# A change to a kernel

A Trainium2 kernel in raw Bass. Each change is traced through the code before it is run; then its result is given, and at the end why.

## The inputs

From the reference program:

~~~python
D_MODEL = 2048
BATCH = 1
SEQ = 256
DEPTH = 2
HEAD_DIM = 128
DN_HEADS = 6
DN_CONV = 4
DN_CHUNK = 64
POOL_WINDOWS = (2, 4, 8, 16)
POOL_GROUPS = 4
POOL_GROUP_DIM = 128
SWA_HEADS = 6
SWA_KV_HEADS = 2
SWA_WINDOW = 128
SWA_BLOCK = 128
ROPE_THETA = 10000.0
D_FF = 5632
FFN_CONV = 3
NORM_EPS = 1e-6
DN_W = DN_HEADS * HEAD_DIM
POOL_W = POOL_GROUPS * POOL_GROUP_DIM
SWA_W = SWA_HEADS * HEAD_DIM
SWA_KV_W = SWA_KV_HEADS * HEAD_DIM
MIX_W = DN_W + POOL_W + SWA_W
IN_SIZES = (3 * DN_W, DN_W, DN_HEADS, DN_HEADS, POOL_W, SWA_W, SWA_KV_W, SWA_KV_W)
IN_W = int(sum(IN_SIZES))
IN_OFFSETS = tuple(int(v) for v in np.cumsum(IN_SIZES)[:-1])
kernel_name = "hybrid_parallel_heads_deltanet_pool_swa"
_drawn_inputs = setup_inputs
def setup_inputs(seed: int = 0) -> dict:
    key = jax.random.key(seed)
    ks = jax.random.split(key, 24)
    f32 = jnp.float32
    def nrm(k, shape, scale):
        return jax.random.normal(k, shape, f32) * scale
    def gain(k, shape):
        return 1.0 + 0.02 * jax.random.normal(k, shape, f32)
    x = jax.random.normal(ks[0], (BATCH, SEQ, D_MODEL), f32)
    offs = jax.random.randint(ks[1], (BATCH, 1), 0, 1024)
    positions = (offs + jnp.arange(SEQ)[None, :]).astype(jnp.int32)
    dt = jnp.exp(jax.random.uniform(ks[2], (DEPTH, DN_HEADS), f32, math.log(1e-3), math.log(1e-1)))
    return {
        "x": x,
        "positions": positions,
        "norm_mix_pre": gain(ks[3], (DEPTH, D_MODEL)),
        "w_in": nrm(ks[4], (DEPTH, D_MODEL, IN_W), D_MODEL ** -0.5),
        "dn_conv_w": nrm(ks[5], (DEPTH, DN_CONV, 3 * DN_W), DN_CONV ** -0.5),
        "dn_a_log": jnp.log(jax.random.uniform(ks[6], (DEPTH, DN_HEADS), f32, 1.0, 16.0)),
        "dn_dt_bias": dt + jnp.log(-jnp.expm1(-dt)),
        "dn_norm_w": gain(ks[7], (DEPTH, HEAD_DIM)),
        "pool_w": nrm(ks[8], (DEPTH, POOL_GROUPS, POOL_GROUP_DIM, POOL_GROUP_DIM), POOL_GROUP_DIM ** -0.5),
        "pool_scale": gain(ks[9], (DEPTH, POOL_W)),
        "swa_sinks": nrm(ks[10], (DEPTH, SWA_HEADS), 1.0),
        "w_out": nrm(ks[11], (DEPTH, MIX_W, D_MODEL), MIX_W ** -0.5),
        "norm_mix_post": gain(ks[12], (DEPTH, D_MODEL)),
        "norm_ffn_pre": gain(ks[13], (DEPTH, D_MODEL)),
        "ffn_w_up": nrm(ks[14], (DEPTH, D_MODEL, 2 * D_FF), D_MODEL ** -0.5),
        "ffn_conv_w": nrm(ks[15], (DEPTH, FFN_CONV, 2 * D_FF), FFN_CONV ** -0.5),
        "ffn_conv_b": nrm(ks[16], (DEPTH, 2 * D_FF), 0.01),
        "ffn_w_down": nrm(ks[17], (DEPTH, D_FF, D_MODEL), D_FF ** -0.5),
        "norm_ffn_post": gain(ks[18], (DEPTH, D_MODEL)),
    }
def setup_inputs(seed=0):
    import zlib
    import numpy as np
    out = dict(_drawn_inputs(seed))
    spreads = {}
    factors = {'dn_norm_w': 3.948, 'pool_scale': 3.342, 'ffn_conv_b': 4.825, 'norm_ffn_post': 3.385}
    for name, (base, spread) in spreads.items():
        noise = np.random.default_rng([zlib.crc32(name.encode()), seed]).standard_normal(out[name].shape)
        drawn = base * np.exp(spread * noise) if base else spread * noise
        out[name] = jnp.asarray(drawn.astype(out[name].dtype))
    for name, factor in factors.items():
        out[name] = (out[name] * factor).astype(out[name].dtype)
    return out
~~~

## The kernel

This version passes the check below. Parts that the changes do not touch are left out, as marked.

~~~python
from contextlib import ExitStack
import concourse.bass as bass
import itertools
import numpy as np
from concourse import mybir
F32 = mybir.dt.float32
F32R = mybir.dt.float32r
I32 = mybir.dt.int32
ALU = mybir.AluOpType
ACT = mybir.ActivationFunctionType
AX = mybir.AxisListType
P = 128
D = 2048
T = 256
# ... lines 15 to 19 left out
DN_TILES = 3 * DN_H
DN_TAPS = 4
CH = 64
# ... lines 23 to 47 left out
HEAD = [(COL_SK, 40), (COL_SV, 42), (COL_SQ, 0), (COL_SQ + 256, 2), (COL_SQ + 512, 4)]
# ... lines 49 to 64 left out
TURNED = tuple([(a, 0), (b, 0)] + [(bank, n) for bank in rest for n in range(2)]
# ... lines 66 to 68 left out
FILL_FULL = dict(turned=8, normed=2, products=2, n_turned=1, residual=(1, 1, 1, 1, 1), step=(1, 1, 1, 1, 2), uw=2,
                 states=(0.5, 0.5, 0.5, 0.5), steps=(0.5, 0.5, 0.5), out=2.5, end=0)
FILL_LAST = dict(turned=7, normed=2, products=2, n_turned=1, residual=(1, 1, 1, 1, 1), step=(1, 1, 1, 1, 1), uw=2,
# ... lines 72 to 74 left out
R_PRE, R_FFN, R_DNC, R_PS = 0, KT, 2 * KT, 2 * KT + DN_TAPS * DN_TILES
R_DNW = R_PS + NPOOL
R_ONE = R_DNW + 1
R_FC = R_ONE
R_FB = R_FC + FFN_TAPS * 2 * FT
R_ALL = R_FB + 2 * FT
FROWS = R_ALL - R_ONE
# ... lines 82 to 91 stand in the diff
    same = (i // CH) == (j // CH)
# ... lines 93 to 99 stand in the diff
    c[:, C_SWA + P:C_SWA + 2 * P] = np.where(j > i, 0, far)
    c[:, C_SWA + 2 * P:C_SWA + 3 * P] = np.where(j <= i, 0, far)
    for g, w in enumerate(WINDOWS):
        c[:, C_COR + 16 * g:C_COR + 16 * (g + 1)] = w / np.minimum(np.arange(16) + 1, w)
    freq = (1.0 / np.float32(10000.0) ** (np.arange(0, HD, 2, dtype=np.float32) / np.float32(HD))).astype(np.float32)
    c[:, C_INVF] = np.concatenate([freq, freq])
    c[:, C_SGN] = np.where(np.arange(P) < HD // 2, 1, -1)
    return c
def trunk(nc, a, out):
    with ExitStack() as ctx:
# ... lines 110 to 112 left out
        def sem(name):
            if name not in used:
                used[name] = ctx.enter_context(nc.semaphore(name))
            return used[name]
# ... lines 117 to 128 left out
        scr = sb("scratch", [P, 18, 512])
        const = sb("const", [P, C_ALL])
# ... lines 131 to 140 left out
        vec = sb("vec", [P, 11, 4])
        soft = sb("soft", [P, 4, REP, 2])
        mhalf = sb("mhalf", [P, 16])
        inv_rms = sb("inv_rms", [P, T])
        scaled = sb("scaled", [P, 2, 2, T])
        gate_half = scaled[:, 0, 0, :]
        ps = ctx.enter_context(nc.psum_tensor("ps", [P, 8, 512], F32))
# ... lines 148 to 154 stand in the diff
        w_post = scr[:, 8:12, :]
        squares = scr[:, 12:16, :]
        y_ab = scr[:, 16:18, :].rearrange("p a (b n) -> p a b n", b=2)
        half = scr[:, 0:2, :].rearrange("p a (b n) -> p a b n", b=2)
        summed = scr[:, 2:4, :].rearrange("p a (b n) -> p a b n", b=2)
        (q_s, k_s, v_s, z_s, attn, _, _, kbeg, kdec, vb, pw, resid, u_m, e1, e2, vs, gb, eg_row) = (
            scr[:, i, :] for i in range(18))
        inv, o_m, low_m = v_s, e1, e1
# ... lines 163 to 171 stand in the diff
            return flat_scr.rearrange("p (h b n) -> p h b n", h=2, n=CH)[:, :, 0:3:2, :]
        def halves(ap):
            return ap.rearrange("p (m c n) -> p m c n", m=4, c=2)
        def state_bank(c):
            return 2 if c else 6
        rope_x, roped = scr[:, 0:2, :].rearrange("p a (b n) -> p (a b) n", n=T), scr[:, 2:4, :].rearrange("p a (b n) -> p (a b) n", n=T)
# ... lines 178 to 184 left out
        def mats(ap):
            return ap.rearrange("p (m n) -> p m n", m=4)
        def over(vec4):
            return vec4.unsqueeze(2).broadcast_to([P, 4, P])
# ... lines 189 to 196 left out
        def at(l):
            return slice(l, l + 1)
# ... lines 199 to 211 left out
        def hold(eng, s, value):
            eng.wait_ge(s, value)
            eng.sem_inc(sem("passed"), 1)
# ... lines 215 to 236 left out
        def gates_act(act, l):
# ... lines 238 to 242 left out
            act.activation(heads_all[:, l, 0, :], heads_all[:, l, 0, :], ACT.Exp)
            act.drain()
            act.activation(gtmp[:, 1], gtmp[:, 1], ACT.Ln, bias=1.0).then_inc(sem("gate_ln"), 1)
        def decays_act(act, l):
            act.wait_ge(sem("gate_sums"), l + 1)
            act.activation(gate[:, 3], gate[:, 1], ACT.Exp)
            act.activation(gate[:, 4], gtmp[:, 3], ACT.Exp)
            act.activation(gate[:, 5:7].rearrange("p v h t -> p (v h t)"), ps[:, 7, 24:48],
                           ACT.Exp).then_inc(sem("gate_exp"), 1)
        def swa_act(act, l, kv, more, last, begin):
            v = l * SWA_KV + kv + 1
            act.wait_ge(sem("v_turned"), v)
            act.activation(v_tok, ps[:, 2, 0:T], ACT.Copy).then_inc(sem("v_tok_ready"), 1)
# ... lines 256 to 258 left out
            for i in range(REP):
                for b in range(2):
                    pr = prob[:, i, 0:P] if b == 0 else prob[:, i, P:3 * P]
                    act.activation(pr, pr, ACT.Exp, bias=soft[:, 1, i, b:b + 1],
                                   accum_out=soft[:, 3, i, b:b + 1])
            act.activation(soft[:, 2], soft[:, 2], ACT.Exp).then_inc(sem("exps_done"), 1)
            more(1, 2, 3)
            act.wait_ge(sem("p_turned"), v)
            for i in range(REP):
                ins = act.activation(prob_t[:, i, :], ps[:, 5 + i, 0:3 * P], ACT.Copy)
# ... lines 269 to 274 left out
        def pool_act(act, l):
            act.wait_ge(sem("pool_mixed"), l + 1)
            for g in range(NPOOL):
                ins = act.activation(act_t[:, T_POOL + g, :], ps[:, 3 + 3 * (g // 2), (g % 2) * T:(g % 2 + 1) * T],
                                     ACT.Copy, scale=par_all[:, l, R_PS + g:R_PS + g + 1])
            ins.then_inc(sem("pool_out"), 1)
        def silu_qkv(act, l, g, ahead=0, parts=(0, 1, 2)):
            bufs = ((0, T_QKV), (1, T_QKV + DN_H), (2, T_QKV + 2 * DN_H))
            hold(act, sem("dn_tapped"), l * 9 + 3 * g + (3 * ahead + parts[-1] + 1))
# ... lines 284 to 287 left out
        def delta_act(act, l, g, more, begin, ahead, last=False):
# ... lines 289 to 291 left out
            act.activation(e2, ps[:, 3, :], ACT.Square).then_inc(sem("k_squared"), 1)
            for c in range(2):
                act.activation(halves(e1)[:, :, 1 - c, :], halves(q_s)[:, :, c, :],
                               ACT.Square).then_inc(sem("q_squared"), 1)
            act.wait_ge(sem("delta_out"), v)
            hold(act, sem("evacuated"), l * A_PAIRS + 4 * g + (P_GROUP + 4 + 2))
            act.activation(z_s, act_t[:, bass.ds(2 * g + T_Z, 2), :].rearrange("p a n -> p (a n)"),
                           ACT.Silu).then_inc(sem("dn_silued"), 1)
            act.preload_act_table_set("exp_and_others")
# ... lines 301 to 316 stand in the diff
            begin(1)
            more(11)
            act.wait_ge(sem("uw_done"), v)
            act.activation(u_m, ps[:, 5, :], ACT.Copy).then_inc(sem("u_copied"), 1)
            if not last:
                act.preload_act_table_set("silu_and_others")
            act.wait_ge(sem("attn_ready"), v)
# ... lines 324 to 328 left out
            for c in range(2):
                r = slice(CH * (1 - c), CH * (2 - c))
                act.activation(e2[r, :], ps[r, state_bank(c), :], ACT.Square).then_inc(sem("o_squared"), 1)
            for c in range(2):
                r = slice(CH * (1 - c), CH * (2 - c))
                act.activation(o_m[r, :], ps[r, state_bank(c), :], ACT.Copy).then_inc(sem("o_copied"), 1)
            more(14, 15)
        def gate_x_dve(dve, l):
            dve.drain()
            dve.tensor_tensor(gtmp[:, 0], ba[:, :, DN_H:NBA].rearrange("p t h -> p h t"),
                              heads_all[:, l, 1, :].unsqueeze(2).broadcast_to([P, DN_H, TT]), ALU.add)
            dve.drain().then_inc(sem("gate_x"), 1)
        def gates_dve(dve, l):
# ... lines 342 to 344 left out
            dve.tensor_scalar(gtmp[:, 2], gtmp[:, 2], 1.0, None, ALU.add)
            dve.drain()
            dve.tensor_tensor(gtmp[:, 0], gtmp[:, 0], gtmp[:, 1], ALU.add)
            dve.reciprocal(gate[:, 2], gtmp[:, 2])
            dve.drain()
            dve.scalar_tensor_tensor(gate[:, 0], gtmp[:, 0], -1.0,
                                     heads_all[:, l, 0, :].unsqueeze(2).broadcast_to([P, DN_H, TT]), ALU.mult, ALU.mult)
            dve.drain().then_inc(sem("gate_g_ready"), 1)
        def decays_dve(dve, l):
# ... lines 354 to 356 left out
            dve.tensor_tensor(gtmp[:, 3].rearrange("p h t -> p (h t)"), ps[:, 7, 12:24],
                              gate[:, 1].rearrange("p h t -> p (h t)"), ALU.subtract)
            dve.drain().then_inc(sem("gate_sums"), 1)
        def rope_dve(dve, l, kv):
# ... lines 361 to 363 left out
            for src, c0, n in ((q3, 0, 3), (k1, 3, 1)):
                for to, of in ((0, 64), (64, 0)):
                    dve.tensor_tensor(rope_x[to:to + 64, c0:c0 + n, :], src[of:of + 64],
                                      sin_t[of:of + 64, :].unsqueeze(1).broadcast_to([64, n, T]), ALU.mult)
                dve.tensor_tensor(roped[:, c0:c0 + n, :], src, cos_t[:].unsqueeze(1).broadcast_to([P, n, T]),
                                  ALU.mult)
            dve.drain()
            dve.tensor_tensor(roped, roped, rope_x, ALU.add).then_inc(sem("roped"), 1)
        def swa_dve(dve, l, kv, more, finish, taps):
# ... lines 373 to 381 left out
            sinks = heads_all[:, l, 2, 3 * kv:3 * kv + 3].unsqueeze(2).broadcast_to([P, REP, 2])
# ... lines 383 to 385 left out
            dve.tensor_tensor(soft[:, 2], sinks, soft[:, 0], ALU.subtract)
# ... lines 387 to 390 left out
            dve.tensor_tensor(soft[:, 3], soft[:, 3], soft[:, 2], ALU.add)
# ... lines 392 to 394 left out
            for b, sl in ((0, slice(0, P)), (1, slice(P, 3 * P))):
                n = P * (b + 1)
                dve.tensor_tensor(prob[:, :, sl], prob[:, :, sl],
                                  soft[:, 3, :, b].unsqueeze(2).broadcast_to([P, REP, n]), ALU.mult)
# ... lines 399 to 411 left out
        def delta_dve(dve, l, g, more, finish, taps, windowed=None, second=3):
# ... lines 413 to 417 left out
            G, GC, BETA, EG, KD = (gate_g[:, i, :] for i in range(5))
            dve.tensor_copy(mats(gb), over(G)).then_inc(sem("g_spread"), 1)
            dve.wait_ge(sem("k_squared"), v)
            dve.tensor_reduce(vec[:, 1, :], mats(e2), AX.X, ALU.add)
            dve.tensor_tensor(vec[:, 6, :], BETA, EG, ALU.mult)
            dve.drain()
            dve.tensor_scalar(vec[:, 1, :], vec[:, 1, :], EPS, None, ALU.add)
            dve.drain().then_inc(sem("k_ms"), 1)
            more(0)
            dve.tensor_tensor(mats(kdec), mats(ps[:, 3, :]), over(KD), ALU.mult)
            dve.wait_ge(sem("k_rs"), v)
            dve.tensor_tensor(vec[:, 2, :], vec[:, 3, :], vec[:, 3, :], ALU.mult)
            dve.tensor_tensor(vec[:, 7, :], BETA, vec[:, 3, :], ALU.mult)
            dve.drain()
            dve.tensor_tensor(vec[:, 6, :], vec[:, 6, :], vec[:, 2, :], ALU.mult)
            dve.scalar_tensor_tensor(vec[:, 10, :], BETA, -1.0, vec[:, 2, :], ALU.mult, ALU.mult)
            dve.drain()
            dve.tensor_tensor(mats(kbeg), mats(ps[:, 3, :]), over(vec[:, 6, :]), ALU.mult)
            dve.wait_ge(sem("kv_turned"), 2 * v)
            dve.tensor_tensor(mats(vb), mats(ps[:, 4, :]), over(vec[:, 7, :]), ALU.mult)
# ... lines 438 to 465 stand in the diff
                more(4 + k)
# ... lines 467 to 480 stand in the diff
            taps(1)
            dve.memset(state, 0.0)
            more(10)
            dve.wait_ge(sem("w_done"), v)
            for c in range(2):
                dve.tensor_copy(w_of[:, :, c, :], halves(ps[:, W_BANKS[c], :])[:, :, c, :])
# ... lines 487 to 489 left out
            for n in range(4):
                t, c = n // 2, n % 2
                for h in range(2):
                    m, b = 2 * h + t, c ^ h
                    r = slice(CH * b, CH * (b + 1))
                    dve.wait_ge(sem("ws_done"), 8 * v - 7 + 2 * n + h)
                    dve.tensor_tensor(v_new[r, h * P:(h + 1) * P], mats(u_m)[r, m, :],
                                      mats(ps[r, state_bank(b), :])[:, m, :],
                                      ALU.subtract).then_inc(sem("v_new_ready"), 1)
# ... lines 499 to 504 left out
                if n < 3:
                    for h in range(2):
                        dve.wait_ge(sem("state_add"), 6 * v - 5 + 2 * n + h)
                        sh = state[:, h * P:(h + 1) * P]
                        dve.scalar_tensor_tensor(sh, sh, gate_g[:, 5 + (c ^ h), 2 * h + t:2 * h + t + 1],
                                                 ps[:, 3 + 4 * h, 0:P], ALU.mult,
                                                 ALU.add).then_inc(sem("state_ready"), 1)
# ... lines 512 to 516 left out
            dve.tensor_reduce(vec[:, 8, :], mats(e2), AX.X, ALU.add)
            dve.drain()
            dve.scalar_tensor_tensor(vec[:, 8, :], vec[:, 8, :], 1.0 / HD, vec[:, 4, :], ALU.mult, ALU.add)
# ... lines 520 to 523 left out
            dve.tensor_tensor(mats(o_m), mats(o_m), over(vec[:, 9, :]), ALU.mult).then_inc(sem("o_ready"), 1)
# ... lines 525 to 535 left out
        def gates_pe(pe, l):
            pe.wait_ge(sem("gate_g_ready"), l + 1)
            gm = gate[:, 0].rearrange("p h t -> p (h t)")
            chunk0, chunk1 = (block[:, CH * c:CH * c + 1].broadcast_to([P, P]) for c in range(2))
            for i, w in enumerate((upper, block, chunk0, chunk1)):
                ins = pe.matmul(ps[:, 7, 12 * i:12 * (i + 1)], w, gm, start=True, stop=True)
            ins.then_inc(sem("gate_summed"), 1)
        def swa_pe(pe, l, kv, more):
# ... lines 544 to 546 left out
            for t in range(TT):
                ins = pe.transpose(ps[:, 2, t * P:(t + 1) * P], act_t[:, T_SV + kv, t * P:(t + 1) * P], ident)
# ... lines 549 to 555 left out
            if kv == 0:
                hold(pe, sem("gate_exp"), l + 1)
            pe.wait_ge(sem("p_ready"), v)
            for i in range(REP):
                for b in range(3):
                    ins = pe.transpose(ps[:, 5 + i, b * P:(b + 1) * P], prob[:, i, b * P:(b + 1) * P], ident)
# ... lines 562 to 565 left out
            for i in range(REP):
                bank, c = 3 + i // 2, (i % 2) * T
                pt = prob_t[:, i, :]
                pe.matmul(ps[:, bank, c:c + P], v_tok[:, 0:P], pt[:, 0:P], start=i != 1, stop=True,
                          skip_group_check=True)
                pe.matmul(ps[:, bank, c + P:c + T], v_tok[:, 0:P], pt[:, P:2 * P], start=False, stop=False,
                          skip_group_check=True)
                ins = pe.matmul(ps[:, bank, c + P:c + T], v_tok[:, P:T], pt[:, 2 * P:3 * P], start=False,
                                stop=True, skip_group_check=True)
# ... lines 575 to 583 left out
        def delta_pe(pe, l, g, more, fill, tail=None, begin=False):
            def four(bank, w, r):
                w, r = mats(w), mats(r)
                for m in range(4):
                    ins = pe.matmul(ps[:, bank, m * P:(m + 1) * P], w[:, m, :], r[:, m, :], start=True, stop=True)
                return ins
            def diagonal(bank, w, r):
# ... lines 591 to 597 stand in the diff
                for m in range(4):
                    for c in range(2):
# ... lines 600 to 610 stand in the diff
                    ins = pe.transpose(ps[:, bank, m * P:(m + 1) * P], mats(src)[:, m, :], ident)
                return ins
            v = l * NG + g + 1
            def turn_kv(v):
                for i, src in enumerate((k_s, v_s)):
                    pe.wait_ge(sem("dn_silued"), 4 * v - 2 + i)
                    turn(3 + i, src).then_inc(sem("kv_turned"), 1)
            if begin:
                turn_kv(v)
# ... lines 620 to 648 stand in the diff
                for c in range(2):
                    r = slice(CH * c, CH * (c + 1))
                    ins = pe.matmul(ps[r, 5, m * P:(m + 1) * P], chunk(inv, c)[:, m, :], vb[r, m * P:(m + 1) * P],
                                    start=m == 0, stop=True, skip_group_check=True)
            ins.then_inc(sem("uw_done"), 1)
            more(fill["uw"])
            for n in range(4):
                t, c = n // 2, n % 2
                def rows_of(h):
                    return slice(CH * (c ^ h), CH * ((c ^ h) + 1))
                for h in range(2):
                    m, b = 2 * h + t, c ^ h
                    pe.wait_ge(sem("state_ready"), 8 * v - 7 + 2 * n + h)
                    pe.matmul(ps[:, state_bank(b), m * P:(m + 1) * P],
                              wq[:, m, 2 * b:2 * b + 2, :].rearrange("p c n -> p (c n)"),
                              state[:, h * P:(h + 1) * P], start=True, stop=False,
                              skip_group_check=True).then_inc(sem("ws_done"), 1)
                more(fill["states"][n])
                hold(pe, sem("v_new_ready"), 8 * v - 7 + 2 * n + 1)
                if n < 3:
                    for h in range(2):
                        m = 2 * h + t
                        pe.matmul(ps[:, 3 + 4 * h, 0:P], kdec[rows_of(h), m * P:(m + 1) * P],
                                  v_new[rows_of(h), h * P:(h + 1) * P],
# ... lines 673 to 680 stand in the diff
                    ins.then_inc(sem("o_done"), 1)
                if n < 3:
                    more(fill["steps"][n])
            more(fill["out"])
            pe.wait_ge(sem("o_copied"), 2 * v)
            if tail is None:
# ... lines 687 to 690 left out
            turn(7, o_m).then_inc(sem("o_turned"), 1)
            more(fill["end"])
        def param_loads(l):
# ... lines 694 to 702 left out
            rest = [(rows2[p0:p0 + r1 - r0, l, b, :], src[l, r0:r1, :])
                    for src, r0, r1, b, p0 in ((fc, 0, 128, 0, 0), (fc, 128, 256, 1, 0),
                                               (fc, 256, 264, 2, 0), (fb, 0, 88, 2, 8))]
            rest += [(heads_all[:, l, i, :], a[name][at(l), :].broadcast_to([P, DN_H]))
# ... lines 707 to 709 left out
        def _(sp):
# ... lines 711 to 714 left out
            def first_pair(s):
                dst, src = raw_a[:, 1, 4 * s:4 * s + 4, :], w_in[0, :, 4 * s:4 * s + 4, HEAD[0][0]:HEAD[0][0] + 256]
                if s < 3:
                    sp.dma_start(dst, src).then_inc(sem(f"first_in{s}"), 16)
                else:
                    sp.dma_start(dst, src).then_inc(landed[1], 16)
# ... lines 721 to 723 left out
            def pair(l, q, j, dst, src):
                sp.wait_ge(lo_done, l * SUBS + 8 * j + (4 * q if q < 3 else 4 * q + 4))
                sp.dma_start(dst, src).then_inc(landed[slot(l, q)], 16)
# ... lines 727 to 732 left out
            def post_weights(l, name):
                sp.dma_start(w_post.rearrange("p a n -> p (a n)"),
                             a[name][at(l), :].broadcast_to([P, D])).then_inc(sem("post_w_in"), 16)
            for l in range(DEPTH):
                sp.wait_ge(sem("mixed"), l + 1)
                if l == 0:
# ... lines 739 to 741 left out
                    sp.dma_start(const[:, C_U:C_ALL], a["consts"][:, C_U:C_ALL]).then_inc(sem("const_in"), 16)
                    sp.dma_start(scr[:, 0, 0:T].bitcast(I32),
                                 a["positions"].broadcast_to([P, T])).then_inc(sem("pos_in"), 16)
# ... lines 745 to 788 left out
        def _(pool):
            pool.memset(mhalf[:], -0.5).then_inc(sem("mhalf_set"), 1)
            pool.wait_ge(sem("mhalf_set"), 1)
            def root(dst, src, n, of, value, done):
                pool.wait_ge(sem(of), value)
                pool.tensor_tensor(dst, src, mhalf[:, 0:n], ALU.pow).then_inc(sem(done), 1)
# ... lines 795 to 798 left out
            def windows(l):
                hold(pool, sem("evacuated"), l * A_PAIRS + (N_IN + 2))
                hold(pool, sem("uw_done"), NG * l + NG)
# ... lines 802 to 806 left out
                for i in range(1, NPOOL):
                    src, dst = win[i % 2], win[(i + 1) % 2]
# ... lines 809 to 828 left out
        def _(act):
# ... lines 830 to 832 left out
            def hi_part(l, q, j, s):
# ... lines 834 to 837 left out
                act.activation(w_hi[:, own(q, s), :], raw_part(l, q, s), ACT.Copy).then_inc(hi_done, 1)
# ... lines 839 to 844 left out
            def gate_hi(l):
                act.wait_ge(sem("gates_in"), 16 * l)
                act.activation(gw_hi, gw_k, ACT.Copy).then_inc(hi_done, 4)
            def pre_norm(l, f, col, blocks=range(8), sums=True):
                later = {1: (0, 0), 2: (0, 1), 3: (0, 2), 4: (0, 3), 5: (1, 0), 6: (1, 1)}
                for b in blocks:
                    for k in (2 * b, 2 * b + 1):
                        if k < 2 or k % 2 == 0:
                            act.wait_ge(sem("h_turned"), turned_count(l, f, k))
                        act.activation(h_hi[:, k, :], turned(f, k), ACT.Copy,
                                       scale=par_all[:, l, col + k:col + k + 1]).then_inc(sem("h_hi_done"), 1)
# ... lines 856 to 860 left out
            def post_norm(l, f, hi_next):
                q_last = P_DOWN + N_DOWN - 1 if f else P_OUT + N_OUT - 1
                def square(t, c):
# ... lines 864 to 869 left out
                    bank = bank_of(f, t, c)
# ... lines 871 to 882 left out
            def x_hi(l, q, j, k, subs=None):
                act.wait_ge(sub_used, l * SUBS + 8 * j + (4 * q if subs is None else subs + 4))
                act.activation(h_hi[:, 2 * (q % 2):2 * (q % 2) + 2, :], act_t[:, bass.ds(k, 2), :],
                               ACT.Copy).then_inc(sem("x_hi_done"), 1)
            def out_x_hi(l, xp):
                act.activation(h_hi[:, 2 * xp:2 * xp + 2, :], act_t[:, OUT_TILES[xp]:OUT_TILES[xp] + 2, :],
                               ACT.Copy).then_inc(sem("x_hi_done"), 1)
# ... lines 890 to 894 left out
            act.dma_start(const[:, 0:C_U], a["consts"][:, 0:C_U]).then_inc(sem("ident_in"), 16)
# ... lines 896 to 898 left out
            for l in range(DEPTH):
                if l == 0:
                    for s in range(4):
# ... lines 902 to 905 left out
                        act.activation(w_hi[:, own(1, s), :], raw[:, 1, s * 1024:(s + 1) * 1024],
                                       ACT.Copy).then_inc(hi_done, 1)
# ... lines 908 to 911 left out
                    act.activation(gw_hi, gw_k, ACT.Copy).then_inc(sem("first_gw_hi"), 1)
# ... lines 913 to 917 left out
                for q in range(2, P_GROUP + 1):
                    hi(l, q)
                    if q == 2:
                        act.wait_ge(sub_used, sub_count(l, 0))
                        act.activation(gate_half[0:N2, :], ps[0:N2, GATE_BANK, T:2 * T],
                                       ACT.Copy).then_inc(sem("gate_half"), 1)
                    if l == 0 and q == 3:
                        act.wait_ge(sem("angle_ready"), 1)
                        act.activation(sin_t[:], scr[:, 1, 0:T], ACT.Sin).then_inc(sem("sined"), 1)
                        act.activation(cos_t[:], scr[:, 1, 0:T], ACT.Sin, scale=0.5).then_inc(sem("sined"), 1)
# ... lines 928 to 936 left out
                def conv_begin(q, tile, count):
                    act.wait_ge(sem("conv_scaled"), l * 9 + count)
                    for i in range(2):
                        ins = act.activation(act_t[:, bass.ds(tile + (T_QKV + i), 1), :].rearrange("p a n -> p (a n)"),
                                             scaled[:, q % 2, i, :], ACT.Copy,
                                             scale=par_all[:, l, bass.ds(tile + (R_DNC + 3 * DN_TILES + i), 1)])
# ... lines 943 to 980 left out
                def ffn_half(l, j, ab):
                    act.wait_ge(sub_used, sub_count(l, P_UP + ab, j))
                    act.activation(half[:, ab], up_pair(ab, T), ACT.Copy).then_inc(sem("half_out"), 1)
# ... lines 984 to 1011 left out
        def _(dve):
# ... lines 1013 to 1015 left out
            def lo_part(l, q, j, s):
                dve.wait_ge(hi_done, l * SUBS + 8 * j + (4 * q + s + 1))
                dve.tensor_tensor(w_lo[:, own(q, s), :], raw_part(l, q, s),
                                  w_hi[:, own(q, s), :].bitcast(F32), ALU.subtract).then_inc(lo_done, 1)
            def mean(kind, l, f, t, ssq, ms):
# ... lines 1021 to 1023 left out
                dve.tensor_scalar(small[:, ms + t:ms + t + 1], small[:, ssq + 16 + t:ssq + 17 + t], 1.0 / D, EPS,
                                  ALU.mult, ALU.add).then_inc(sem(kind + "_ms"), 1)
# ... lines 1026 to 1028 left out
            def gate_lo(l):
                dve.wait_ge(hi_done, l * SUBS + 4)
                dve.tensor_tensor(gw_lo, gw_k, gw_hi.bitcast(F32), ALU.subtract).then_inc(lo_done, 4)
            def h_low(l, f, col, b):
                for k in (2 * b, 2 * b + 1):
                    dve.wait_ge(sem("h_hi_done"), 32 * l + (16 * f + (k if b == 0 else 2 * b + 1) + 1))
                    dve.scalar_tensor_tensor(h_lo[:, k, :], turned(f, k), par_all[:, l, col + k:col + k + 1],
                                             h_hi[:, k, :].bitcast(F32), ALU.mult,
                                             ALU.subtract).then_inc(sem("h_lo_done"), 1)
# ... lines 1038 to 1048 left out
            def update_first(l, f):
                dve.wait_ge(sem("post_rs"), 4 * l + (2 * f + 2))
                for i, name in enumerate(("x_first", "x_new1")):
                    xc = x[:, 1, 256 * i:256 * (i + 1)]
                    dve.scalar_tensor_tensor(xc, h_tok[:, 1, 256 * i:256 * (i + 1)], small[:, 45:46], xc,
                                             ALU.mult, ALU.add).then_inc(sem(name), 1)
            def update(l, f, t, c):
# ... lines 1056 to 1058 left out
                dve.scalar_tensor_tensor(xc, h_tok[:, t, c * 512:(c + 1) * 512], small[:, 44 + t:45 + t], xc,
                                         ALU.mult, ALU.add).then_inc(sem(f"x_new{t}"), 1)
            def norm_in(l, f, lo_next, late=lambda t, c: None):
# ... lines 1062 to 1072 left out
                if l == 0 and f == 0:
                    dve.wait_ge(sem("first_gw_hi"), 1)
                    dve.tensor_tensor(gw_lo, gw_k, gw_hi.bitcast(F32), ALU.subtract).then_inc(sem("first_gw_lo"), 1)
                pre_mean(l, f, 0)
                pre_mean(l, f, 1)
            def norm_out(l, f, lo_next):
# ... lines 1079 to 1094 left out
                dve.scalar_tensor_tensor(small[:, 41:42], small[:, 7:8], 1.0 / D, small[:, 21:22], ALU.mult,
                                         ALU.add).then_inc(sem("post_ms"), 1)
# ... lines 1097 to 1118 left out
            def x_lo(l, q, j, k, f, m):
                dve.wait_ge(sem("x_hi_done"), l * (N_OUT + N_DOWN) + f * N_OUT + 2 * j + (m + 1))
                sl = slice(2 * (q % 2), 2 * (q % 2) + 2)
                dve.tensor_tensor(h_lo[:, sl, :], act_t[:, bass.ds(k, 2), :], h_hi[:, sl, :].bitcast(F32),
                                  ALU.subtract).then_inc(sem("x_lo_done"), 1)
            def out_x_lo(l, xp):
                dve.wait_ge(sem("x_hi_done"), l * (N_OUT + N_DOWN) + xp + 1)
                sl = slice(2 * xp, 2 * xp + 2)
                dve.tensor_tensor(h_lo[:, sl, :], act_t[:, OUT_TILES[xp]:OUT_TILES[xp] + 2, :], h_hi[:, sl, :].bitcast(F32),
                                  ALU.subtract).then_inc(sem("x_lo_done"), 1)
# ... lines 1129 to 1169 left out
            for l in range(DEPTH):
# ... lines 1171 to 1173 left out
                def rows(q):
# ... lines 1175 to 1219 left out
                def conv_scale(q, j):
                    dve.wait_ge(sub_used, sub_count(l, q, j))
                    dve.tensor_tensor(scaled[:, q % 2], rows(q), inv_pair, ALU.mult).then_inc(sem("evacuated"), 1)
# ... lines 1223 to 1247 left out
                hold(dve, sem("gate_exp"), l + 1)
# ... lines 1249 to 1276 left out
                for u in range(9, 4 * N_OUT):
                    q, p, _, _ = out_sub(u)
                    lo_part(l, q, 0, p)
                    if u == 9:
                        hold(dve, sem("pool_out"), l + 1)
# ... lines 1282 to 1287 left out
                def taps(l, j, ab):
                    dve.wait_ge(sem("half_out"), l * N_UP + 2 * j + (ab + 1))
                    dve.tensor_tensor(summed[:, ab], up_pair(ab, 0), half[:, ab],
                                      ALU.add).then_inc(sem("evacuated"), 1)
# ... lines 1292 to 1333 left out
        def _(pe):
# ... lines 1335 to 1347 left out
            def up_high(q, s, kk, i):
                k, c = 4 * s + kk, 256 * kk + 128 * i
                pe.matmul(ps[:, up_bank(q - P_UP, i), :], w_hi[:, own(q, s), c:c + P],
                          h_both[:, k, :, :].rearrange("p a n -> p (a n)"), start=k == 0, stop=False,
                          skip_group_check=True)
# ... lines 1353 to 1381 left out
            def h_ready(l, f, k):
                hold(pe, sem("h_lo_done"), 32 * l + (16 * f + k + 1))
            def turn(l, f, c):
                for t in range(TT):
                    turn_half(l, f, c, t)
# ... lines 1387 to 1402 left out
            def turn_two(l, f):
# ... lines 1404 to 1406 left out
                else:
                    pe.wait_ge(sem("first_par"), 16 * N_FIRST)
                    pe.transpose(ps[:, 4, 0:R_ONE], rows1[0:R_ONE, 0, :],
                                 ident[0:R_ONE, 0:R_ONE]).then_inc(sem("params_turned"), 1)
# ... lines 1411 to 1440 left out
            def spread_rms(l, f):
                pe.wait_ge(sem("pre_rs"), 4 * l + (2 * f + 2))
                for t in range(TT):
                    ins = pe.matmul(ps[:, RMS_BANK, t * P:(t + 1) * P], small[:, 52 + t:53 + t].broadcast_to([P, P]),
                                    ident, start=True, stop=True)
# ... lines 1446 to 1463 left out
            def pair_b(l, q, j, m, f, first):
                pe.wait_ge(sem("x_lo_done"), l * (N_OUT + N_DOWN) + f * N_OUT + 2 * j + (m + 1))
                for s in range(4):
                    if first and f == 1 and s == 2:
                        hold(pe, sem("evacuated"), l * A_PAIRS + (N_IN + N_UP + 2))
# ... lines 1469 to 1477 left out
            def out_tile(l, u, t, k, c, at_c):
                _, s, kind, xp = out_sub(u)
                tok, cols = slice(t * P, (t + 1) * P), slice(512 * at_c, 512 * (at_c + 1))
# ... lines 1481 to 1492 left out
            def out_rest(l):
                hold(pe, sem("pool_out"), l + 1)
                for u in range(N_SOON, 4 * N_OUT - 4):
# ... lines 1496 to 1503 left out
                    for t in range(TT):
                        for c in range(2):
                            if u == N_SOON and t == 1 and c == 1:
                                hold(pe, sem("delta_out"), l * NG + NG + 1)
# ... lines 1508 to 1548 left out
            pe.wait_ge(sem("mhalf_set"), 1)
# ... lines 1550 to 1623 left out
~~~

## The check

Each version is built for the chip and then run in the instruction-level simulator with its race detector on. The run must end, and the outputs must be finite and agree with the reference within bounds. A version can fail by a data race, a semaphore race, a deadlock, NaN or inf, wrong values, a read of memory that it has not written, or a refusal by the build. The simulator fills memory that was never written with NaN and refuses most reads of bytes that still belong to an earlier tile.

## Change 1, to the kernel above

~~~diff
--- before.py
+++ after.py
@@ -82,10 +82,12 @@
 C_ID, C_TWO = 0, P
 C_U, C_LS, C_BD = P + NBA, 2 * P + NBA, 3 * P + NBA
 C_SWA = 4 * P + NBA
+C_UP = C_LS + CH
 C_COR = C_SWA + 3 * P
 C_INVF = C_COR + NPOOL * 16
 C_SGN = C_INVF + 1
-C_ALL = C_SGN + 1
+C_IDP = C_SGN + 1
+C_ALL = C_IDP + CH
 def constants():
     c = np.zeros((P, C_ALL), np.float32)
     i, j = np.arange(P)[:, None], np.arange(P)[None, :]
@@ -93,7 +95,10 @@
     c[:, C_ID:C_ID + P] = i == j
     c[:, C_TWO:C_U] = (i % NBA == np.arange(NBA)) & (i < N2)
     c[:, C_U:C_U + P] = same & (i <= j)
-    c[:, C_LS:C_LS + P] = same & (i > j)
+    r, n = i % CH, j[:, 0:CH]
+    c[:, C_LS:C_LS + CH] = r > n
+    c[:, C_UP:C_UP + CH] = r <= n
+    c[:, C_IDP:C_IDP + CH] = r == n
     c[:, C_BD:C_BD + P] = same
     far = np.float32(-1e30)
     c[:, C_SWA:C_SWA + P] = np.where(j <= i, 0, far)
@@ -148,7 +153,7 @@
         ident = const[:, C_ID:C_ID + P]
         two_rows = const[:, C_TWO:C_U]
         upper = const[:, C_U:C_U + P]
-        lower = const[:, C_LS:C_LS + P]
+        lower_p, upper_p, ident_p = (const[:, c0:c0 + CH] for c0 in (C_LS, C_UP, C_IDP))
         block = const[:, C_BD:C_BD + P]
         inv_pair = inv_rms[:].unsqueeze(1).broadcast_to([P, 2, T])
         h_tok = scr[:, 0:8, :].rearrange("p a (b n) -> p (a b n)", b=1).rearrange("p (t d) -> p t d", t=TT)
@@ -163,9 +168,13 @@
         v_new, state = vs[:, 0:256], vs[:, 256:512]
         wq = scr[:, 5:7, :].rearrange("p a (m n) -> p (a m) n", m=2).rearrange("p m (c n) -> p m c n", c=4)
         w_of, qd_of = wq[:, :, 0:4:3, :], wq[:, :, 1:3, :]
-        RESID_BANKS, STEP_BANKS, W_BANKS = (3, 2), (6, 5), (7, 6)
+        RESID_BANK, STEP_BANK, W_BANKS = 3, 6, (7, 2)
+        def packed(ap):
+            return ap[:, 0:4 * CH].rearrange("p (m n) -> p m n", m=4)
         def chunk(ap, c):
-            return mats(ap)[CH * c:CH * (c + 1), :, CH * c:CH * (c + 1)]
+            return packed(ap)[CH * c:CH * (c + 1)]
+        def four_times(mask):
+            return mask.unsqueeze(1).broadcast_to([P, 4, CH])
         def places(i, c):
             n = (5 - 2 * c) * CH
             flat_scr = scr[:, :, :].rearrange("p a n -> p (a n)")[:, i * 512 + CH * c:i * 512 + CH * c + 2 * n]
@@ -301,16 +310,14 @@
             more(0, 1)
             more(2)
             act.wait_ge(sem("decay_arg"), v)
-            act.activation(e1, e1, ACT.Exp, scale=-1.0)
-            act.activation(e2, e2, ACT.Exp).then_inc(sem("decayed"), 1)
+            act.activation(packed(e1), packed(e1), ACT.Exp, scale=-1.0)
+            act.activation(packed(e2), packed(e2), ACT.Exp).then_inc(sem("decayed"), 1)
             act.activation(eg_row, ps[:, 2, :], ACT.Exp).then_inc(sem("eg_spread"), 1)
             more(3, 4)
             more(5)
             for k in range(5):
                 act.wait_ge(sem("residual"), 5 * v - 4 + k)
-                for c in range(2):
-                    act.activation(chunk(resid, c), chunk(ps[:, RESID_BANKS[c], :], c),
-                                   ACT.Copy).then_inc(sem("resid_copied"), 1)
+                act.activation(packed(resid), packed(ps[:, RESID_BANK, :]), ACT.Copy).then_inc(sem("resid_copied"), 1)
                 if k == 0:
                     begin(0)
                 more(6 + k)
@@ -438,28 +445,31 @@
             dve.drain().then_inc(sem("scaled"), 1)
             more(1)
             dve.wait_ge(sem("gc_rows"), v)
-            dve.tensor_tensor(mats(gb), mats(ps[:, 2, :]), over(GC), ALU.subtract)
-            dve.drain()
-            dve.tensor_scalar(e1, gb, 0.0, None, ALU.max)
-            dve.tensor_scalar(e2, gb, 0.0, None, ALU.min)
+            for c in range(2):
+                rows = slice(CH * c, CH * (c + 1))
+                dve.tensor_tensor(chunk(gb, c), halves(ps[:, 2, :])[rows, :, c, :],
+                                  GC[rows].unsqueeze(2).broadcast_to([CH, 4, CH]), ALU.subtract)
+            dve.drain()
+            dve.tensor_scalar(packed(e1), packed(gb), 0.0, None, ALU.max)
+            dve.tensor_scalar(packed(e2), packed(gb), 0.0, None, ALU.min)
             dve.drain().then_inc(sem("decay_arg"), 1)
             dve.tensor_scalar(vec[:, 4, :], ps[:, 5, 0:4], -2.0 * EPS * HD, EPS * EPS * HD, ALU.mult, ALU.add)
             more(2)
             dve.wait_ge(sem("decayed"), v)
             for m in range(4):
-                em = mats(e1)[:, m, :]
-                dve.scalar_tensor_tensor(em, em, vec[:, 10, m:m + 1], lower, ALU.mult, ALU.mult)
+                em = packed(e1)[:, m, :]
+                dve.scalar_tensor_tensor(em, em, vec[:, 10, m:m + 1], lower_p, ALU.mult, ALU.mult)
             dve.drain()
             dve.wait_ge(sem("kk_done"), v)
-            dve.tensor_tensor(pw, ps[:, 6, :], e1, ALU.mult).then_inc(sem("n_ready"), 1)
-            dve.drain()
-            dve.tensor_tensor(mats(low_m), ident.unsqueeze(1).broadcast_to([P, 4, P]), mats(pw), ALU.subtract)
+            dve.tensor_tensor(packed(pw), packed(ps[:, 6, :]), packed(e1), ALU.mult).then_inc(sem("n_ready"), 1)
+            dve.drain()
+            dve.tensor_tensor(packed(low_m), four_times(ident_p), packed(pw), ALU.subtract)
             dve.wait_ge(sem("n_turned"), v)
-            dve.tensor_tensor(mats(inv), mats(ps[:, 5, :]), ident.unsqueeze(1).broadcast_to([P, 4, P]),
-                              ALU.add).then_inc(sem("inv_ready"), 2)
+            dve.tensor_tensor(packed(inv), packed(ps[:, 5, :]), four_times(ident_p),
+                              ALU.add).then_inc(sem("inv_ready"), 1)
             more(3)
             finish(0)
-            dve.tensor_tensor(mats(e2), mats(e2), upper.unsqueeze(1).broadcast_to([P, 4, P]), ALU.mult)
+            dve.tensor_tensor(packed(e2), packed(e2), four_times(upper_p), ALU.mult)
             dve.wait_ge(sem("eg_spread"), v)
             dve.tensor_tensor(qd_of, halves(q_s), halves(eg_row), ALU.mult)
             for k in range(5):
@@ -467,14 +477,13 @@
                 if 1 <= k < DN_TAPS:
                     taps(0, (k,))
                 dve.wait_ge(sem("inv_product"), 5 * v - 4 + k)
-                for c in range(2):
-                    dve.scalar_tensor_tensor(chunk(inv, c), chunk(inv, c), 2.0, chunk(ps[:, STEP_BANKS[c], :], c),
-                                             ALU.mult, ALU.subtract).then_inc(sem("inv_ready"), 1)
+                dve.scalar_tensor_tensor(packed(inv), packed(inv), 2.0, packed(ps[:, STEP_BANK, :]), ALU.mult,
+                                         ALU.subtract).then_inc(sem("inv_ready"), 1)
                 dve.drain()
                 if k == 0:
                     dve.drain()
                     dve.wait_ge(sem("qk_done"), v)
-                    dve.tensor_tensor(attn, ps[:, 7, :], e2, ALU.mult).then_inc(sem("attn_ready"), 1)
+                    dve.tensor_tensor(packed(attn), packed(ps[:, 7, :]), packed(e2), ALU.mult).then_inc(sem("attn_ready"), 1)
                 if k == second:
                     finish(1)
             more(9)
@@ -591,7 +600,7 @@
                 for m in range(4):
                     for c in range(2):
                         cols = slice(m * P + CH * c, m * P + CH * (c + 1))
-                        ins = pe.matmul(ps[CH * c:CH * (c + 1), bank, cols], w[:, cols], r[:, cols], start=m == 0,
+                        ins = pe.matmul(chunk(ps[:, bank, :], c)[:, m, :], w[:, cols], r[:, cols], start=m == 0,
                                         stop=True, skip_group_check=True)
                 return ins
             def by_chunk(banks, w, r):
@@ -600,11 +609,17 @@
                         ins = pe.matmul(halves(ps[:, banks[c], :])[:, m, c, :], mats(w)[CH * c:CH * (c + 1), m, :],
                                         chunk(r, c)[:, m, :], start=m == 0, stop=True, skip_group_check=True)
                 return ins
-            def chunks(banks, w, r):
+            def chunks(bank, w, r):
                 for m in range(4):
                     for c in range(2):
-                        ins = pe.matmul(chunk(ps[:, banks[c], :], c)[:, m, :], chunk(w, c)[:, m, :], chunk(r, c)[:, m, :],
+                        ins = pe.matmul(chunk(ps[:, bank, :], c)[:, m, :], chunk(w, c)[:, m, :], chunk(r, c)[:, m, :],
                                         start=m == 0, stop=True, skip_group_check=True)
+                return ins
+            def turn_chunks(bank, src):
+                for m in range(4):
+                    for c in range(2):
+                        ins = pe.matmul(chunk(ps[:, bank, :], c)[:, m, :], chunk(src, c)[:, m, :],
+                                        ident_p[CH * c:CH * (c + 1)], start=m == 0, stop=True, skip_group_check=True)
                 return ins
             def turn(bank, src):
                 for m in range(4):
@@ -620,29 +635,31 @@
                 return
             more(fill["turned"])
             pe.wait_ge(sem("q_squared"), 2 * v)
-            for m in range(4):
-                pe.matmul(ps[:, 5, m:m + 1], mats(e1)[:, m, :], mhalf[:, 0:1], start=True, stop=True)
             pe.wait_ge(sem("g_spread"), v)
             for m in range(4):
                 ins = pe.matmul(ps[:, 2, m * P:(m + 1) * P], mats(gb)[:, m, :], upper, start=True, stop=True)
             ins.then_inc(sem("gc_rows"), 1)
+            for m in range(4):
+                for c in range(2):
+                    pe.matmul(ps[CH * c:CH * (c + 1), 5, m:m + 1], halves(e1)[:, m, c, :], mhalf[:, 0:1],
+                              start=m == 0, stop=True, skip_group_check=True)
             diagonal(6, k_s, k_s).then_inc(sem("kk_done"), 1)
             pe.wait_ge(sem("delta_out"), v)
             diagonal(7, k_s, q_s).then_inc(sem("qk_done"), 1)
             more(fill["normed"])
             more(fill["products"])
-            pe.wait_ge(sem("n_ready"), v)
             pe.wait_ge(sem("eg_spread"), v)
-            turn(5, pw).then_inc(sem("n_turned"), 1)
+            hold(pe, sem("n_ready"), v)
+            turn_chunks(5, pw).then_inc(sem("n_turned"), 1)
             more(fill["n_turned"])
             for k in range(5):
-                hold(pe, sem("inv_ready"), 12 * v - 10 + 2 * k)
-                chunks(RESID_BANKS, inv, low_m).then_inc(sem("residual"), 1)
+                hold(pe, sem("inv_ready"), 6 * v - 5 + k)
+                chunks(RESID_BANK, inv, low_m).then_inc(sem("residual"), 1)
                 more(fill["residual"][k])
-                hold(pe, sem("resid_copied"), 10 * v - 8 + 2 * k)
-                chunks(STEP_BANKS, resid, inv).then_inc(sem("inv_product"), 1)
+                hold(pe, sem("resid_copied"), 5 * v - 4 + k)
+                chunks(STEP_BANK, resid, inv).then_inc(sem("inv_product"), 1)
                 more(fill["step"][k])
-            pe.wait_ge(sem("inv_ready"), 12 * v)
+            pe.wait_ge(sem("inv_ready"), 6 * v)
             pe.wait_ge(sem("attn_ready"), v)
             by_chunk(W_BANKS, kbeg, inv).then_inc(sem("w_done"), 1)
             for m in range(4):
@@ -673,8 +690,7 @@
                                   start=True, stop=True).then_inc(sem("state_add"), 1)
                 for h in range(2):
                     m, b = 2 * h + t, c ^ h
-                    cols = slice(m * P + CH * b, m * P + CH * (b + 1))
-                    ins = pe.matmul(ps[rows_of(1 - h), state_bank(b), m * P:(m + 1) * P], attn[rows_of(h), cols],
+                    ins = pe.matmul(ps[rows_of(1 - h), state_bank(b), m * P:(m + 1) * P], packed(attn)[rows_of(h), m, :],
                                     v_new[rows_of(h), h * P:(h + 1) * P], start=False, stop=True,
                                     skip_group_check=True)
                 if n == 3:
~~~

### Trace

1. The diff, in order.
   - Constants: `C_UP = C_LS + CH`, `C_IDP = C_SGN + 1`, `C_ALL = C_IDP + CH`, with three [P, 64] masks.
   - Views: `lower_p`, `upper_p`, `ident_p`; `RESID_BANK` 3, `STEP_BANK` 6, `W_BANKS` (7, 2); `packed` (columns 0:256) and a new `chunk`.
   - ACT: exps on packed e1 and e2; one residual copy per trip, so one `resid_copied`.
   - DVE: packed gb, e1, e2, pw, low_m, inv, attn; `inv_ready` rises by 1 each time.
   - PE: `diagonal`, `chunks`, the new `turn_chunks`, the q-sum matmuls (bank 5) moved below `gc_rows`, new wait counts, packed attn as weights.

2. Constants. The old lower mask took 128 columns from C_LS. Now 64 go to `r > n` and 64 to `r <= n`, ending where C_BD begins. `C_IDP` begins at C_SGN+1 and has 64 columns. `const` is sized `C_ALL`, and the load `const[:, C_U:C_ALL]` brings the new columns in. With r = i % 64, row 70 gets r = 6, so each chunk has its own 64×64 identity. The host array and tile agree, so each new mask is written before use by the same load as `upper`.

3. Packed layout. `packed(ap)[64c:64c+64]` gives [64, 4, 64]. In `diagonal`, m=0, c=0 writes rows 0–63, columns 0–63; m=3, c=1 writes rows 64–127, columns 192–255. `start=m == 0` clears bits for the quadrants written only, per the Trainium skill's PSUM page, so c=1 leaves c=0 alone, and later m finds clear bits and overwrites. Values land where DVE reads `packed(ps[:, 6, :])`.

4. Does `chunks` into one bank from two row tiles collide? For c=0 the operands sit at rows 0–63 and the output on partitions 0–63; for c=1 both are on 64–127. The same skill page measures the error for different row tiles in one bank × quadrant, and here quadrants are disjoint, although it also quotes a vendor rule naming the whole bank. The printed u-product into `ps[r, 5, ...]` has the same shape of access. No fault is claimed here.

5. Counts. `inv_ready` gets 1 before the loop and 5 in it, 6 per v. For v=1: k=0 waits 6−5+0=1, k=2 waits 3, k=4 waits 5, final wait 6. For v=2 the first is 7, one past the earlier 6. `resid_copied` at v=1: k=0 waits 1, k=2 waits 3, k=4 waits 5; v=2 begins at 6. The ACT side waits `5 * v - 4 + k` on `residual`, unchanged. The counts agree.

6. Banks. Residual in 3: DVE reads of `ps[:, 3, :]` for kdec and kbeg precede `inv_ready` on its queue, and PE holds that. W in 2: the earlier readers are DVE (before `n_ready`) and ACT's eg_row (`eg_spread`, waited by PE). Bank 7 is released by `attn_ready`. W copies into `w_of` against the state products in bank 2 depend on lines 487–489, which are left out; bank 6 stood in the same relation before.

7. The moved q sums. Their producer is ACT: squares of q written into `halves(e1)[:, :, 1 - c, :]`, with `q_squared`; PE waits `2 * v`, so the operand is ready. Output partitions 64c and columns m equal the old full-width form, and start=m == 0 is sound. Legality is fine: [128, 64] weights against `mhalf[:, 0:1]`.

8. The question is what tells DVE that these sums have finished. Before the change PE issued the four sums, then the four gb products, and the last carried `ins.then_inc(sem("gc_rows"), 1)`. Since the skill's TensorE page has matmuls completing in program order, `gc_rows` covered the sums. After the change the order is: gb products for m=0..3, then the `gc_rows` increment on m=3, then eight matmuls reading `halves(e1)[:, m, c, :]` and writing `ps[.., 5, m:m+1]`. The increment fires before them.

9. DVE after `dve.wait_ge(sem("gc_rows"), v)`, at v=1: two subtractions into packed gb, a drain, then `dve.tensor_scalar(packed(e1), packed(gb), 0.0, None, ALU.max)`. That writes e1 columns 0–255 on all partitions. PE's matmuls at m=0 and m=1 read columns 0–255 of e1. No wait stands between on DVE, and PE does not wait for DVE before those matmuls. A write and a read of the same SBUF bytes are unordered.

10. The next read: `dve.tensor_scalar(vec[:, 4, :], ps[:, 5, 0:4], ...)` follows `dve.drain().then_inc(sem("decay_arg"), 1)`. It comes ahead of `decayed` and ahead of `kk_done`, the first increment PE issues after the sums. A `dve.drain()` empties DVE only. So the read of bank 5 columns 0–3 is unordered with PE's write to them, a PSUM bank conflict as well.

11. Could another wait close it? The hunk prints DVE contiguously from the `gc_rows` wait to the bank 5 read; `more(1)` runs before the wait, and `more(2)` after the read. Earlier DVE waits (`k_rs`, `kv_turned`) cannot follow matmuls that PE issues after `gc_rows`. `kk_done` would cover them, but its wait comes later. The suspicion stands.

12. Remaining places. `turn_chunks(5, pw)` writes bank 5 after `n_ready`, which follows the vec 4 read on DVE. The attn weights are [64, 64] on `rows_of(h)` with v_new on the same rows. Overwriting gb after `gc_rows` is ordered with its PE readers. low_m keeps the order: pw read, drain, e1 rewritten, `inv_ready`.

13. Forecast: the packing itself traces clean. The moved q sums leave both e1 (DVE overwrite against PE read) and bank 5 (PE write against DVE read) without an ordering edge in every group. This is independent of timing for a race detector, so it is met at the first delta group, ahead of any wrong value in the outputs.

Verdict before the run: it fails with a data race (chance of passing: 4 in 100).

### Result

The version failed with a data race.

~~~text
RaceCondition: Single-core race (core 0)
WRITE(scratch) without proper synchronization with prior op READ(scratch) which is PE instruction #1113, but this WRITE is only synchronized with PE instructions through #1112.
Prior Instruction I-6508 :  PE Matmult out=[dt.float32@ps_set+2560:[[4096, 64], [1, 1]]] in=[dt.float32@mhalf_set:[[16, 128], [1, 1]], dt.float32@scratch_set+6656:[[9216, 128], [1, 64]]] start_tensor_calc=True stop_tensor_calc=True tile_size=(128, 64) tile_position=(0, 0) 
Current Instruction I-2633 : DVE TensorScalarPtr out=[dt.float32@scratch_set+6656:[[9216, 128], [1, 256]]] in=[dt.float32@scratch_set+8192:[[9216, 128], [1, 256]], 0] op0=AluOpType.max reverse0=False op1=AluOpType.bypass reverse1=False apply_transpose=False is_tensor_scalar_addr=False is_scalar_tensor_tensor=False is_tensor_tensor_scan=False negate_second_output=False 
~~~

## Trying a fix

Steps 8 and 9 found it. PE #1113, `out` at `ps_set+2560`, 64 partitions and one column, is the first q-sum matmul; #1112 carries `gc_rows`. The DVE `max` into `scratch_set+6656` is `packed(e1)`. The sums must again precede `gc_rows`, which also covers step 10's bank 5 read.

~~~diff
--- before.py
+++ after.py
@@ -636,12 +636,12 @@
             more(fill["turned"])
             pe.wait_ge(sem("q_squared"), 2 * v)
+            for m in range(4):
+                for c in range(2):
+                    pe.matmul(ps[CH * c:CH * (c + 1), 5, m:m + 1], halves(e1)[:, m, c, :], mhalf[:, 0:1],
+                              start=m == 0, stop=True, skip_group_check=True)
             pe.wait_ge(sem("g_spread"), v)
             for m in range(4):
                 ins = pe.matmul(ps[:, 2, m * P:(m + 1) * P], mats(gb)[:, m, :], upper, start=True, stop=True)
             ins.then_inc(sem("gc_rows"), 1)
-            for m in range(4):
-                for c in range(2):
-                    pe.matmul(ps[CH * c:CH * (c + 1), 5, m:m + 1], halves(e1)[:, m, c, :], mhalf[:, 0:1],
-                              start=m == 0, stop=True, skip_group_check=True)
             diagonal(6, k_s, k_s).then_inc(sem("kk_done"), 1)
             pe.wait_ge(sem("delta_out"), v)
~~~

With the eight sums issued before the four gb products, the `gc_rows` increment on the last product covers both the e1 reads and the bank 5 writes. No count or allocation changes, and the sums return to their old place behind `q_squared`. The risk is a second fault hidden behind the first, such as the new use of bank 2 for W against left-out lines 487 to 489. The printed waits make that unlikely. Chance of passing: 88 in 100.

The patched version passed the check.

The run bears out the cause: with the eight sums ahead of the `gc_rows` increment the race is gone, and no second fault showed; the patched version was not run on a chip. The patch cures the fault. It gives up only the moved place of the sums, so DVE again waits for them as before the change, and keeps the packed layout, the counts and the banks.

## Why change 1 failed

The rule is that a semaphore increment covers the matmul that carries it and the matmuls issued before it, because TensorE completes matmuls in program order, as the Trainium skill's TensorE page says. It covers nothing issued later. Before the change the sums stood ahead of the increment on the last gb product, so the one wait of DVE for `gc_rows` protected both e1 and bank 5.

The fault could show on a chip: the skill's overview calls unsynchronized access by independent engines a real hazard, and an overwritten e1 would give wrong sums. How often the timing would hit is not known.

The trace in hindsight. The forecast was right, and steps 8 and 9 decided it. One clause of step 9 is too wide: PE does wait for DVE's `g_spread` before those matmuls, but DVE raises it ahead of the `max`, so it does not order the `max` with the sums. The bank 5 read of step 10 was not reported, since the run stopped at the e1 pair; the patched version orders it too. It keeps the layout, counts and bank choices of steps 2 to 6, so those doubts are settled for this check. The two row tiles in one bank of step 4 were not run on a chip, and step 6 rested partly on left-out lines.

To carry over. When matmuls are moved past the instruction that carries a semaphore increment, check every consumer of that semaphore for buffers the moved matmuls read and PSUM they write, including later overwrites of their operands.
